# A change to a kernel

A Trainium2 kernel in raw Bass. Each change is traced through the code before it is run; then its result is given, and at the end why.

## The inputs

From the reference program:

~~~python
D_MODEL = 1024
BATCH = 1
SEQ = 256
DEPTH = 2
N_META = 16
GRID_W = 64
GLA_HEADS = 4
GLA_DK = 64
GLA_DV = 128
GLA_KEY = GLA_HEADS * GLA_DK
GLA_VAL = GLA_HEADS * GLA_DV
GLA_RANK = 16
GLA_TAU = 16.0
CHUNK = 64
ATT_HEADS = 8
ATT_KV_HEADS = 2
HEAD_DIM = 64
ATT_Q = ATT_HEADS * HEAD_DIM
ATT_KV = ATT_KV_HEADS * HEAD_DIM
Q_BLOCK = 128
ROPE_THETA = 10000.0
D_FF = 2816
EPS = 1e-6
IN_SIZES = (GLA_KEY, GLA_KEY, GLA_VAL, GLA_VAL, GLA_RANK, GLA_RANK,
            ATT_Q, ATT_KV, ATT_KV, D_MODEL, D_MODEL)
D_IN = sum(IN_SIZES)
SPLIT_POINTS = tuple(int(s) for s in np.cumsum(IN_SIZES)[:-1])
N_MIXERS = 2
N_CONV_LAYERS = (DEPTH + N_MIXERS - 1) // N_MIXERS
N_ATTN_LAYERS = DEPTH // N_MIXERS
CONV_WIDTH = 3
N_HEADS = 16
KV_LATENT = 128
N_IDX_HEADS = 8
IDX_DIM = 64
TOPK_MAX = 256
ATTN_IN_WIDTH = N_HEADS * KV_LATENT + KV_LATENT + N_IDX_HEADS * IDX_DIM + IDX_DIM + N_IDX_HEADS
N_BUCKETS = 32
MAX_DISTANCE = 128
N_GROUPS = 8
EXPERTS_PER_GROUP = 8
LN_EPS = 1e-5
def setup_inputs(seed=0):
    out = dict(first_inputs(seed))
    for name, value in second_inputs(seed + 1).items():
        if name != "x":
            out[name + "_2"] = value
    return out
def setup_inputs(seed=0):
    import zlib
    import numpy as np
    out = dict(_drawn_inputs(seed))
    spreads = {}
    factors = {'gla_gn': 3.408,
     'q_norm': 8.0,
     'k_norm': 8.0,
     'b_merge': 7.234,
     'kv_norm_g_2': 8.0,
     'kidx_ln_g_2': 6.977,
     'kidx_ln_b_2': 8.0,
     'router_bg_2': 8.0,
     'router_be_2': 8.0}
    for name, (base, spread) in spreads.items():
        noise = np.random.default_rng([zlib.crc32(name.encode()), seed]).standard_normal(out[name].shape)
        drawn = base * np.exp(spread * noise) if base else spread * noise
        out[name] = __import__('jax').numpy.asarray(drawn.astype(out[name].dtype))
    for name, factor in factors.items():
        out[name] = (out[name] * factor).astype(out[name].dtype)
    return out
~~~

## The kernel

This version passes the check below. Parts that the changes do not touch are left out, as marked.

~~~python
from contextlib import ExitStack
import numpy as np
import concourse.bass as bass
from concourse import mybir
ALU = mybir.AluOpType
# ... lines 6 to 11 stand in the diff
KD = D // P
SEQ, META = 256, 16
T = SEQ + META
TILES = [(0, 128), (128, 128), (256, 16)]
FF = 2816
NF = FF // P
# ... lines 18 to 21 left out
NH2 = 16
# ... lines 23 to 27 left out
SLOTS = 32
MORE = 16
# ... lines 30 to 37 stand in the diff
    def add(self, name, n):
        self.at[name] = (self.n, n)
        self.n += n
    def __call__(self, buf, name, rows=P):
# ... lines 42 to 114 left out
    put("first", np.tile(SLOTS * np.arange(NE), (P, 1)))
# ... lines 116 to 120 left out
        self.w13, self.w2, self.sel, self.g_full, self.xg, self.up, self.hs, self.t = w13, w2, sel, g_full, xg, up, hs, t
        self.sg, self.ht, self.y, self.ys, self.put, self.added, self.ps, self.ss = sg, ht, y, ys, put, added, ps, ss
class Steps:
    def __init__(self, eng, own):
        self.eng, self.own, self.sent, self.seen, self.last = eng, own, {}, {}, None
    def done(self, ins, sem=None):
        sem = sem or self.own
        self.sent[sem] = self.sent.get(sem, 0) + 1
        ins.then_inc(sem, 1)
        self.last = (sem, self.sent[sem])
    def settle(self):
        self.eng.wait_ge(*self.last)
    def need(self, sem, k=1):
        self.seen[sem] = self.seen.get(sem, 0) + k
        self.eng.wait_ge(sem, self.seen[sem])
def weight_plan(w):
    plan = []
    def rows(src, a=None, b=None):
        v = src.rearrange("(k p) n -> p k n", p=P)
        return v if a is None else v[:, :, a:b]
    def cols(label, src, ranges):
        def view(buf):
            n = sum(b - a for a, b in ranges)
            v = buf[:, 0:KD * n].rearrange("p (k n) -> p k n", k=KD)
            at, out = 0, []
            for a, b in ranges:
                out.append((v[:, :, at:at + b - a], rows(src, a, b)))
                at += b - a
            return out
        plan.append((label, view))
    def ffn(l, j):
        for g in range(NF // 2):
            def up(buf, g=g):
                v = buf[:, :].rearrange("p (m k n) -> p m k n", m=2, k=KD)
                return [(v[:, 0], rows(w["ffn_w_gate"][l, j], g * 256, g * 256 + 256)),
                        (v[:, 1], rows(w["ffn_w_up"][l, j], g * 256, g * 256 + 256))]
            plan.append((("up", l, j, g), up))
        for c in range(4):
            for h in range(2):
                def down(buf, c=c, h=h):
                    v = buf[:, 0:11 * 256].rearrange("p (k n) -> p k n", k=11)
                    return [(v, rows(w["ffn_w_down"][l, j][h * 11 * P:(h + 1) * 11 * P], c * 256, c * 256 + 256))]
                plan.append((("down", l, j, c, h), down))
    def tall(label, src, kk):
        def view(buf):
            return [(buf[:, 0:kk * D].rearrange("p (k n) -> p k n", k=kk), rows(src))]
# ... lines 167 to 192 left out
    for c in range(4):
        def view(buf, c=c):
            v = buf[:, :].rearrange("p (k n) -> p k n", k=NH2)
            return [(v, rows(w["attn_w_out_2"][0], 256 * c, 256 * c + 256))]
# ... lines 197 to 219 stand in the diff
            return CL(CST, name, rows)
        def small(name, rows=P):
            return SL(SM, name, rows)
        class Arena:
            def __init__(self, start=0):
                self.n = start
            def __call__(self, *shape):
                n = int(np.prod(shape))
                v = ARENA[:, self.n:self.n + n]
                self.n += n
                assert self.n <= ARENA_N, self.n
                names = "abcd"[:len(shape)]
                kw = {names[i]: shape[i] for i in range(1, len(shape))}
                return v.rearrange(f"p ({' '.join(names)}) -> p {' '.join(names)}", **kw) if kw else v
        bank_full = {e: [sem(f"bank{b}_full_{e}") for b in range(8)] for e in ("act", "dve")}
# ... lines 235 to 241 stand in the diff
        h_tile = sem("h_tile")
        sum_tile = sem("sum_tile")
        x_tile = sem("x_tile")
        sq_ready = sem("sq_ready")
        std_ready = sem("std_ready")
        xn_ready = sem("xn_ready")
        silu_ready = sem("silu_ready")
        hid_ready = sem("hid_ready")
        a2d, a2p = sem("act_result_for_dve"), sem("act_result_for_pe")
        d2a, d2p = sem("dve_result_for_act"), sem("dve_result_for_pe")
        rows_done = sem("products_from_other_rows_done")
        pv_done = sem("values_product_done")
        gla_ready = sem("decayed_keys_ready")
        tbl_row, tbl_w, tbl_r = sem("bias_row_ready"), sem("bias_table_written"), sem("bias_table_read")
        ids_ready = sem("ids_ready")
        M = []
        for l in range(2):
            M.append(MoeSignals(
                w13=[sem(f"moe{l}_w13_ready{i}") for i in range(GROUP)],
                w2=[sem(f"moe{l}_w2_ready{i}") for i in range(GROUP)],
                **{k: sem(f"moe{l}_{name}") for k, name in (
# ... lines 263 to 266 left out
        stored = sem("stored")
        plan = weight_plan(w)
# ... lines 269 to 285 stand in the diff
        QR, GA, GB, BT, AT = a(6, T), a(KD, T), a(KD, T), a(4, T), a(4, T)
        PR, PT, ST1 = a(2, T), a(2, 3, 128), a(8, 4)
        GT, BC, EL = a(4, T), a(4, T), a(4, T)
        QB, XR = Arena(a.n)(6, T), Arena(a.n + 6 * T)(6, T)
        QD, KI, KE = a(2, 2, T), a(2, 2, T), a(2, 2, T)
        KET = SQ[:, 0:6, :].rearrange("p a b -> p (a b)")[:, 0:1536].rearrange("p (a b c) -> p a b c", a=3, b=2)
        ST = a(2, 4, 256)
# ... lines 293 to 303 stand in the diff
        XTOK, XG, HS, YS, SGM, HT, PUT, PUT2 = a(2, D), a(KD, P), a(512), a(512), a(64), a(64), a(2, SEQ), a(SEQ)
        LG, E8, G8, OHG, ES, OH = a(2, 72), a(2, 8), a(8, 2), a(2, 8), a(2, 8), a(2, 2, 8)
# ... lines 306 to 323 left out
        def _(pe):
            st = Steps(pe, None)
            held = {}
            def claim(b):
                if b in held:
                    st.need(bank_free[held.pop(b)][b])
            def products(b, reader, freer, groups):
                claim(b)
                for g in groups:
                    if g is None:
                        st.done(ins, rows_done)
                        st.settle()
                        continue
                    for i, (o, l, r) in enumerate(g):
                        ins = nc.tensor.matmul(o, l, r, start=(i == 0), stop=(i == len(g) - 1))
                st.done(ins, bank_full[reader][b])
                if freer:
                    held[b] = freer
            def turns(b, reader, freer, items):
# ... lines 343 to 347 left out
                if freer:
                    held[b] = freer
            def slot(label):
                s, ready, _ = where[label]
                pe.wait_ge(w_ready[s], ready)
# ... lines 353 to 362 stand in the diff
                    st.need(sq_ready)
                    ins = nc.tensor.matmul(bank[b][:, 0:x.shape[1]], const(wgt), x, start=(k == 0),
                                           stop=(k == len(tiles) - 1))
                st.done(ins, bank_full[reader][b])
            def rms_norm():
                column_means(7, "mean_d", rows(SQ), "act")
            def layer_norm(b):
# ... lines 370 to 375 left out
                held[b] = "dve"
                column_means(b + 1, "mean_d", rows(SQ, SEQ), "act")
# ... lines 378 to 417 stand in the diff
                    products(6 + m % 2, "act", "act",
                             [[(bank[6 + m % 2][:, 0:T], v[:, k, m * P:(m + 1) * P], x) for k, x in enumerate(rows(XN))]])
                used(("gate", l, c))
            def mixer(l):
# ... lines 422 to 470 left out
                def scores(n):
                    h, t = units[n]
                    a_, nt = TILES[t]
# ... lines 474 to 484 left out
                def values(n):
                    h, t = units[n]
                    a_, nt = TILES[t]
# ... lines 488 to 513 left out
                for d in range(2):
                    g = []
                    for h in (0, 2, 1, 3):
# ... lines 517 to 519 left out
                        for t in range(2):
                            for c in range(2):
                                at = t * P + c * 64
# ... lines 523 to 550 left out
                for h in range(4):
                    hp, by_row = 64 * (h % 2), {0: [], 64: []}
                    tile = slice(h // 2 * P, h // 2 * P + P)
                    for c in range(4):
                        r0, t, at = 64 * (c % 2), c // 2, c * 64
# ... lines 556 to 596 left out
            def bias_rows():
                for h in range(NH2):
                    st.need(d2p)
                    products(h % 2, "act", "act",
                             [[(bank[h % 2][:, 0:384], const("ones", 32), BROW[0:32, h, :])]])
# ... lines 602 to 622 stand in the diff
                products(0, "dve", "dve", [[(bank[0][:, 0:SEQ], v[:, k, 0:P], x) for k, x in enumerate(xs)]])
                products(1, "dve", "dve",
                         [[(bank[1][64 * half:64 * half + 64, 0:SEQ], v[:, k, P:P + 64], x)
                           for k, x in enumerate(xs)] for half in range(2)])
# ... lines 627 to 631 left out
                for m in range(4):
                    products(3 + m, "act", "act",
                             [[(bank[3 + m][:, 0:SEQ], v[:, k, m * P:(m + 1) * P], x) for k, x in enumerate(xs)]])
                used(("d_qi",))
# ... lines 636 to 652 stand in the diff
                    hp = 64 * (h % 2)
# ... lines 654 to 665 stand in the diff
                def scores(n):
                    h, t = units[n]
                    products(n % 2, "dve", "dve",
# ... lines 669 to 689 left out
                for n in range(len(units) + 2):
# ... lines 691 to 694 left out
                    if n >= 2:
# ... lines 696 to 708 stand in the diff
                         [[(bank[0][:, t * 72:(t + 1) * 72], X2[:, k, t * P:(t + 1) * P], RW[:, k, :])
# ... lines 710 to 742 left out
                def down(b, u, i):
# ... lines 744 to 762 left out
                def group(i):
                    peeled = isinstance(i, int)
                    gather(i)
                    for u in range(GROUP):
# ... lines 767 to 773 stand in the diff
                                                   start=(k < 4), stop=(k >= 4), tile_position=(0, 32 * q))
                        ins.then_inc(m.up, 1)
# ... lines 776 to 817 left out
        def _(act):
            st = Steps(act, act_step)
            A = nc.scalar.activation
            def mark(s):
                st.settle()
                st.done(act.nop(), s)
# ... lines 824 to 854 stand in the diff
                    dst = (GA, GB)[g // 8][:, g % 8, :]
                    st.need(bank_full["act"][b])
                    at = l * 16 + g
                    st.done(A(dst, bank[b][:, 0:T], ACT.Sigmoid, bias=small("bmerge")[:, at:at + 1]),
                            bank_free["act"][b])
            def mixer(l):
# ... lines 861 to 910 left out
                for h in range(4):
                    st.need(bank_full["act"][2 + h])
# ... lines 913 to 923 stand in the diff
                    if k >= 2:
# ... lines 925 to 949 stand in the diff
                        h, t = units[n]
# ... lines 951 to 954 left out
                    if 2 <= n < len(units) + 2:
                        m, t = n - 2, units[n - 2][1]
                        copy(PT2[:, m % 2, 0:t + 1, :], 2 + m % 2,
# ... lines 958 to 964 stand in the diff
                for x in (E8, G8[:, 0:2, 0:1]):
                    st.need(d2a)
                    st.done(A(x, x, ACT.Exp), a2d)
# ... lines 968 to 972 left out
                def rows_out(b):
                    act.wait_ge(m.y, b + 1)
                    atleast(act, m.added, b)
                    A(YS[:, :], DOWN[:, :], ACT.Copy).then_inc(m.ys, 1)
                def group(i):
                    peeled = isinstance(i, int)
                    for u in range(GROUP):
                        b = GROUP * i + u
                        act.wait_ge(m.up, b + 1)
                        atleast(act, m.t, b)
                        A(HS[:, :], UP[:, :], ACT.Copy).then_inc(m.hs, 1)
# ... lines 984 to 987 left out
                        A(SGM[:, :], TURN[:, 0:64], ACT.Silu).then_inc(m.sg, 1)
                group(0)
                rows_out(GROUP * own_and_more(act, l, group) - 1)
                for b in range(4):
                    copy(YT[:, b // 2, b % 2 * 512:b % 2 * 512 + 512], b, bank[b][:, :])
            act.wait_ge(loaded, 48)
            bias_rows()
# ... lines 995 to 1001 stand in the diff
            experts(0)
# ... lines 1003 to 1008 left out
        def _(dve):
            st = Steps(dve, dve_step)
            v = nc.vector
            TT, TS, STT = v.tensor_tensor, v.tensor_scalar, v.scalar_tensor_tensor
            def mark(s):
                st.settle()
                st.done(dve.nop(), s)
            def then(ins, s=None):
                st.done(ins, s)
                st.settle()
            def bcast(x, n):
# ... lines 1020 to 1025 stand in the diff
                for k in range(KD):
                    st.done(STT(out[:, k, 0:n], H[:, k, 0:n], small(gain)[:, at + k:at + k + 1], RS[:, 0:n],
                                ALU.mult, ALU.mult), s)
            def layer_norm(b, gain, bias, i):
# ... lines 1030 to 1035 left out
                for k in range(KD):
                    at = i * KD + k
                    st.done(TS(X2[:, k, :], R2[:, k, :], small(gain)[:, at:at + 1], small(bias)[:, at:at + 1],
                               ALU.mult, ALU.add), x_tile)
            def sum_from(b, k):
                st.need(bank_full["dve"][b])
# ... lines 1042 to 1053 stand in the diff
                        st.need(bank_full["dve"][b])
                        st.done(STT(H[:, k, :], bank[b][:, 0:T], 0.5, H[:, k, :], ALU.mult, ALU.add), h_tile)
                        mark(bank_free["dve"][b])
            def mixer(l):
# ... lines 1058 to 1090 left out
                def chunks(x):
# ... lines 1092 to 1176 left out
            def convolution():
                st.done(v.memset(CV_U[:, :, 0:2], 0.0))
                for k in range(KD):
                    u, o, t0 = CV_U[:, k % 2, :], CV_V[:, k, :], CV_T[:, k % 2, :]
                    b = 3 * (k % 2)
                    w_ = [small("convk")[:, j * KD + k:j * KD + k + 1] for j in range(3)]
                    st.need(a2d)
                    st.need(bank_full["dve"][b + 2])
                    then(TT(u[:, 2:SEQ + 2], CV_C[:, k % 2, :], bank[b + 2][:, 0:SEQ], ALU.mult),
                         bank_free["dve"][b + 2])
                    mark(d2a)
                    then(TS(t0, u[:, 0:SEQ], w_[0], None, ALU.mult))
# ... lines 1189 to 1199 stand in the diff
                st.need(bank_full["dve"][1])
                st.done(v.tensor_copy(KX, bank[1][:, 0:SEQ]), d2p)
                mark(bank_free["dve"][1])
                st.need(bank_full["dve"][2])
                st.done(TS(WI, bank[2][:, 0:16].rearrange("p (a b) -> p a b", a=2), 8.0 ** -0.5, None, ALU.mult),
                        bank_free["dve"][2])
                st.need(bank_full["dve"][7])
# ... lines 1207 to 1217 stand in the diff
                    ns = P * (t + 1)
                    sc = SC[:, t, 0:ns]
                    acc = const("future").rearrange("p (a b) -> p a b", a=2)[:, t, 0:ns] if h == 0 else sc
# ... lines 1221 to 1261 left out
            def experts(l):
# ... lines 1263 to 1331 left out
                def select(i, done_before):
                    atleast(dve, m.ss, done_before)
                    atleast(dve, m.g_full, 2 * i)
                    for t in range(2):
                        TS(GS[:, t, :], const("iota"), SLC[:, t:t + 1], None, ALU.is_equal).then_inc(m.ss, 1)
# ... lines 1337 to 1341 left out
                    TS(SLC, SLC, float(-GROUP * SLOTS), None, ALU.add).then_inc(m.ss, 1)
                select(0, 0)
                def group(i):
# ... lines 1345 to 1351 left out
                    for u in range(GROUP):
# ... lines 1353 to 1355 left out
                        STT(o, ROWS[:, 0, :], PC[:, u:u + 1], ROWS[:, 2, :], ALU.is_equal, ALU.mult).then_inc(m.ps, 1)
                        atleast(dve, m.put, b)
                        STT(PUT2, ROWS[:, 1, :], PC[:, u:u + 1], ROWS[:, 3, :], ALU.is_equal, ALU.mult).then_inc(m.ps, 1)
                        dve.wait_ge(m.ps, 2 * b + 2)
                        TT(o, o, PUT2, ALU.add).then_inc(m.put, 1)
# ... lines 1361 to 1364 left out
                    TS(PC, PC, float(GROUP * SLOTS), None, ALU.add).then_inc(m.ss, 1)
# ... lines 1366 to 1370 left out
            bias_rows()
            for l in range(2):
# ... lines 1373 to 1379 stand in the diff
            layer_norm(0, "ln2g", "ln2b", 0)
            x_at["attention"] = st.sent[x_tile]
# ... lines 1382 to 1387 left out
        def _(pool):
            skew = P * 513
            pool.wait_ge(tbl_row, 1)
# ... lines 1391 to 1409 stand in the diff
            def load_w2(l, u, e):
                sp.dma_start(W2B[:, u, :].rearrange("p (k n) -> p k n", k=2),
                             w["exp_w2_2"][l][bass.ds(e, 1)].rearrange("o (k p) n -> p (o k) n", p=P)
                             ).then_inc(M[l].w2[u], 16)
            def expert_weights(l, i, own):
                for u in range(GROUP):
                    b = GROUP * i + u
                    e = b if own else sp.value_load(IDS[0:1, bass.ds(b - NE, 1)], min_val=0, max_val=NE - 1)
                    sp.wait_ge(M[l].up, b - GROUP + 1)
# ... lines 1419 to 1422 left out
            for label, view in plan:
                s, _, before = where[label]
                if view is None:
                    l = label[1]
                    sp.dma_start(RW[:, :, 0:8], w["router_wg_2"][l].rearrange("(k p) n -> p k n", p=P)
# ... lines 1428 to 1434 stand in the diff
                    if l == 0:
                        sp.wait_ge(*last_use["down", 1, 1, 3, 1])
# ... lines 1437 to 1447 left out
                if before is not None:
                    sp.wait_ge(*last_use[before])
                for dst, src in view(RING_B[s]):
                    sp.dma_start(dst, src).then_inc(w_ready[s], 16)
            sp.wait_ge(x_tile, x_at["end"])
            sp.dma_start(out_dram, X2).then_inc(stored, 16)
# ... lines 1454 to 1456 left out
def pack_smalls(x):
# ... lines 1458 to 1462 left out
    def tiles(v):
# ... lines 1464 to 1466 left out
    put("gains", tiles(x["norm_gains"]))
    put("final", tiles(x["final_norm"]))
# ... lines 1469 to 1474 left out
    put("kvg", tiles(x["kv_norm_g_2"]))
# ... lines 1476 to 1482 left out
    a, _ = s.at["gla_w"]
# ... lines 1484 to 1503 left out
~~~

## The check

Each version is built for the chip and then run in the instruction-level simulator with its race detector on. The run must end, and the outputs must be finite and agree with the reference within bounds. A version can fail by a data race, a semaphore race, a deadlock, NaN or inf, wrong values, a read of memory that it has not written, or a refusal by the build. The simulator fills memory that was never written with NaN and refuses most reads of bytes that still belong to an earlier tile.

## Change 1, to the kernel above

~~~diff
--- before.py
+++ after.py
@@ -6,6 +6,7 @@
 ACT = mybir.ActivationFunctionType
 AX = mybir.AxisListType
 F32 = mybir.dt.float32
+F32R = mybir.dt.float32r
 I32 = mybir.dt.int32
 P = 128
 D = 1024
@@ -30,8 +31,9 @@
 NBLK = NE + MORE
 GROUP = 4
 NG0, NG = NE // GROUP, NBLK // GROUP
-RING = 4
+RING = 3
 SLOT = 4096
+HIGHS, CHUNK = 3, 1408
 class Layout:
     def __init__(self):
         self.at, self.n = {}, 0
@@ -197,23 +199,59 @@
         plan.append((("d_out", c), view))
     plan.append((("moe", 1), None))
     return plan
-ARENA_N = 24300
+def chunk_plan(plan):
+    chunks = []
+    def add(label, view, k, cols):
+        chunks.append((label, k, cols, view))
+    for label, _ in plan:
+        kind = label[0]
+        if kind == "up":
+            for ft in range(2):
+                for m in range(2):
+                    add(label, lambda buf, m=m, ft=ft: buf[:, 0:SLOT].rearrange(
+                        "p (m k n) -> p m k n", m=2, k=KD)[:, m, :, ft * P:(ft + 1) * P], KD, P)
+        elif kind == "down":
+            for dt in range(2):
+                add(label, lambda buf, dt=dt: buf[:, 0:11 * 256].rearrange(
+                    "p (k n) -> p k n", k=11)[:, :, dt * P:(dt + 1) * P], 11, P)
+        elif kind == "conv":
+            for q in (1, 2, 0):
+                add(label, lambda buf, q=q: buf[:, 0:KD * 384].rearrange(
+                    "p (k n) -> p k n", k=KD)[:, :, q * P:(q + 1) * P], KD, P)
+        elif kind in ("convout", "d_q"):
+            for m in range(4):
+                add(label, lambda buf, m=m: buf[:, 0:SLOT].rearrange(
+                    "p (k n) -> p k n", k=KD)[:, :, m * P:(m + 1) * P], KD, P)
+        elif kind == "d_out":
+            for m in range(2):
+                for h in range(2):
+                    add(label, lambda buf, m=m, h=h: buf[:, 0:SLOT].rearrange(
+                        "p (k n) -> p k n", k=NH2)[:, KD * h:KD * h + KD, m * P:(m + 1) * P], KD, P)
+    return chunks
+ARENA_N = 24200
 def build_model(nc, w, cst_dram, small_dram, h0_dram, table_dram, out_dram):
     CL, SL = const_layout(), small_layout()
     with ExitStack() as ctx:
-        def sb(name, shape, dt=F32):
+        twins = {}
+        def sb(name, shape, dt=F32, twin=False):
+            if twin:
+                with nc.sbuf_tensor(name + "_rounded", shape, F32R) as t:
+                    twins[name] = t
             return ctx.enter_context(nc.sbuf_tensor(name, shape, dt))
+        def rounded(view):
+            return bass.AP(tensor=twins[view.tensor.name], offset=view.offset, ap=view.ap)
         def sem(name):
             return ctx.enter_context(nc.semaphore(name))
         CST, SM = sb("CST", [P, CL.n]), sb("SM", [P, SL.n])
         H = sb("H", [P, KD, T])
-        XN = sb("XN", [P, KD, T])
-        SQ = sb("SQ", [P, KD, T])
+        XN = sb("XN", [P, KD, T], twin=True)
+        SQ = sb("SQ", [P, KD, T], twin=True)
         RS = sb("RS", [P, T])
         RW = sb("RW", [P, KD, 72])
         IDS = sb("IDS", [1, MORE + 1], I32)
-        RING_B = [sb(f"wring{i}", [P, SLOT]) for i in range(RING)]
-        ARENA = sb("ARENA", [P, ARENA_N])
+        RING_B = [sb(f"wring{i}", [P, SLOT], twin=True) for i in range(RING)]
+        RING_B.append(sb("wring3", [P, HIGHS * CHUNK], twin=True))
+        ARENA = sb("ARENA", [P, ARENA_N], twin=True)
         bank = [ctx.enter_context(nc.psum_tensor(f"bank{i}", [P, 512], F32)) for i in range(8)]
         X2, R2 = H[:, :, 0:SEQ], XN[:, :, 0:SEQ]
         def const(name, rows=P):
@@ -235,7 +273,10 @@
         bank_free = {e: [sem(f"bank{b}_free_{e}") for b in range(8)] for e in ("act", "dve")}
         act_step, dve_step = sem("act_step"), sem("dve_step")
         w_ready = [sem(f"w_ready{i}") for i in range(RING)]
-        half_used = sem("down_half_used")
+        half_used = sem("half_sum_done")
+        wh_ready, wl_ready = sem("weights_high_ready"), sem("weights_low_ready")
+        x_made, xh_ready, xl_ready = sem("split_input_ready"), sem("input_high_ready"), sem("input_low_ready")
+        xa_ready, o_made = sem("attention_input_high_ready"), sem("head_output_ready")
         x_at = {}
         loaded = sem("loaded")
         rw_ready = sem("router_weights_ready")
@@ -269,17 +310,25 @@
         where, count, owner, n = {}, [0] * RING, [None] * RING, 0
         for label, view in plan:
             if view is None:
-                where[label] = (0, 0, list(owner))
+                where[label] = (0, 0, owner + [before_it])
                 n, owner = 0, [None] * RING
                 continue
             s = n % RING
             n += 1
             count[s] += 16 * len(view(RING_B[s]))
             where[label] = (s, count[s], owner[s])
-            owner[s] = label
+            owner[s] = before_it = label
+        chunks = chunk_plan(plan)
+        def chunk_views(c):
+            label, k, n, view = chunks[c]
+            at = c % HIGHS * CHUNK
+            high = RING_B[RING][:, at:at + k * n].rearrange("p (k n) -> p k n", k=k)
+            return view(RING_B[where[label][0]]), high
+        chunk_use = {}
         last_use = {}
         a = Arena()
         HID, SG = a(NF, T), a(2, T)
+        HIDH = Arena(a.n)(NF, T)
         BROW, BBUF = a(NH2, 384), a(NH2, 384)
         a = Arena()
         QK, VA, RA, LR, VB = a(4, T), a(3, 512), a(4, T), a(T), a(3, 128)
@@ -293,11 +342,13 @@
         ATT, ATM, DEC = a(2, 8, 64), a(2, 64), a(4, 4)
         S2 = SQ[:, 0:6, :]
         a = Arena()
-        CV_C, CV_U, CV_T, CV_V = a(2, SEQ), a(2, SEQ + 2), a(2, SEQ), a(KD, SEQ)
+        CV_C, CV_U, CV_T, CV_V, CV_H = a(2, SEQ), a(2, SEQ + 2), a(2, SEQ), a(KD, SEQ), a(KD, SEQ)
         a = Arena()
         CK, CKN, CKT, KX, KN2, WI = a(SEQ), a(SEQ), a(2, P), a(SEQ), a(SEQ), a(2, 8)
         QI, Q2, O2 = a(4, SEQ), a(NH2, SEQ), a(NH2, SEQ)
-        SC, WK, MSK = a(2, SEQ), a(2, SEQ), a(2, SEQ)
+        MSK = a(2, SEQ)
+        SC, WK = Arena(a.n)(2, SEQ), Arena(a.n + 2 * SEQ)(2, SEQ)
+        O2H = a(NH2, SEQ)
         BIAS0, BIAS1 = a(NH2, P), a(NH2, SEQ)
         RL, LG2, PR2, PT2, M8, ST2 = a(2, SEQ), a(2, SEQ), a(2, SEQ), a(2, 2, P), a(8), a(8, 4)
         a = Arena()
@@ -353,10 +404,35 @@
                 return RING_B[s]
             def used(label):
                 last_use[label] = st.last
+            progress = {"chunk": 0}
+            def split_sum(o, tiles, start=True, stop=True, before=None):
+                c = progress["chunk"]
+                progress["chunk"] += 1
+                low, high = chunk_views(c)
+                pe.wait_ge(wl_ready, c + 1)
+                for k, (xh, xl) in enumerate(tiles):
+                    if before:
+                        before(k)
+                    for j, (a_, x) in enumerate(((low, xh), (high, xl), (high, xh))):
+                        ins = nc.tensor.matmul(o, rounded(a_[:, k, :]), rounded(x),
+                                               start=(start and k == 0 and j == 0),
+                                               stop=(stop and k == len(tiles) - 1 and j == 2))
+                return ins
+            def chunk_done(ins, s):
+                st.done(ins, s)
+                chunk_use[progress["chunk"] - 1] = st.last
+                last_use[chunks[progress["chunk"] - 1][0]] = st.last
+            def split_products(b, reader, tiles):
+                claim(b)
+                n = tiles[0][0].shape[1]
+                chunk_done(split_sum(bank[b][:, 0:n], tiles), bank_full[reader][b])
+                held[b] = reader
             def cols_of(label, n):
                 return slot(label)[:, 0:KD * n].rearrange("p (k n) -> p k n", k=KD)
             def rows(x, n=T):
                 return [x[:, k, 0:n] for k in range(KD)]
+            def pairs(high, low, n, m=T):
+                return [(high[:, k, 0:m], low[:, k, 0:m]) for k in range(n)]
             def column_means(b, wgt, tiles, reader):
                 claim(b)
                 for k, x in enumerate(tiles):
@@ -378,40 +454,31 @@
                 st.need(x_tile, KD)
             def ffn(l, j):
                 rms_norm()
-                for g in range(NF // 2):
-                    v = slot(("up", l, j, g))[:, :].rearrange("p (m k n) -> p m k n", m=2, k=KD)
-                    for ft in range(2):
-                        pair = 2 * ((2 * g + ft) % 2)
-                        if 2 * g + ft >= 2:
-                            st.need(hid_ready)
-                        for m, e in ((0, "act"), (1, "dve")):
-                            claim(pair + m)
-                            for k in range(KD):
-                                if g == 0 and ft == 0 and m == 0:
-                                    st.need(xn_ready)
-                                ins = nc.tensor.matmul(bank[pair + m][:, 0:T], v[:, m, k, ft * P:(ft + 1) * P],
-                                                       XN[:, k, :], start=(k == 0), stop=(k == KD - 1))
-                            st.done(ins, bank_full[e][pair + m])
-                    used(("up", l, j, g))
+                tiles = pairs(SQ, XN, KD)
+                for f in range(NF):
+                    pair = 2 * (f % 2)
+                    if f >= 2:
+                        st.need(hid_ready)
+                    for m, e in ((0, "act"), (1, "dve")):
+                        claim(pair + m)
+                        ins = split_sum(bank[pair + m][:, 0:T], tiles,
+                                        before=(lambda k: st.need(xn_ready)) if f == 0 and m == 0 else None)
+                        chunk_done(ins, bank_full[e][pair + m])
+                tiles = pairs(HIDH, HID, NF)
                 for c in range(4):
                     for h in range(2):
-                        v = slot(("down", l, j, c, h))[:, 0:11 * 256].rearrange("p (k n) -> p k n", k=11)
                         for dt in range(2):
                             b = (4 if c % 2 == 0 else 0) + dt
                             if h == 0:
                                 claim(b)
-                            for f in range(11):
-                                if c == 0 and dt == 0 and h * 11 + f >= NF - 2:
-                                    st.need(hid_ready)
-                                ins = nc.tensor.matmul(bank[b][:, 0:T], v[:, f, dt * P:(dt + 1) * P],
-                                                       HID[:, h * 11 + f, :], start=(h == 0 and f == 0),
-                                                       stop=(h == 1 and f == 10))
+                            last_hidden = lambda f: st.need(hid_ready) if f >= 9 else None
+                            ins = split_sum(bank[b][:, 0:T], tiles[h * 11:h * 11 + 11], start=(h == 0), stop=(h == 1),
+                                            before=last_hidden if (c, h, dt) == (0, 1, 0) else None)
                             if h == 1:
-                                st.done(ins, bank_full["dve"][b])
+                                chunk_done(ins, bank_full["dve"][b])
                                 held[b] = "dve"
-                            elif dt == 1:
-                                st.done(ins, half_used)
-                        used(("down", l, j, c, h))
+                            else:
+                                chunk_done(ins, half_used)
             def gate_block(l, c):
                 v = cols_of(("gate", l, c), 512)
                 for m in range(4):
@@ -602,21 +669,12 @@
             def convolution():
                 st.need(x_tile, KD)
                 for k in range(KD):
-                    v = cols_of(("conv", k), 384)
                     for q, e in ((1, "act"), (2, "dve"), (0, "dve")):
-                        b = 3 * (k % 2) + q
-                        products(b, e, e, [[(bank[b][:, 0:SEQ], v[:, kk, q * P:(q + 1) * P], x)
-                                            for kk, x in enumerate(rows(X2, SEQ))]])
-                    used(("conv", k))
+                        split_products(3 * (k % 2) + q, e, pairs(SQ, XN, KD, SEQ))
                 st.need(d2p, KD)
                 for c in range(2):
-                    v = cols_of(("convout", c), 512)
                     for m in range(4):
-                        b = (6, 7)[m % 2]
-                        products(b, "dve", "dve",
-                                 [[(bank[b][:, 0:SEQ], v[:, kk, m * P:(m + 1) * P], x)
-                                   for kk, x in enumerate(rows(CV_V, SEQ))]])
-                    used(("convout", c))
+                        split_products(6 + m % 2, "dve", pairs(CV_H, CV_V, KD, SEQ))
             def attention():
                 v = cols_of(("d_idx",), 200)
                 xs = rows(X2, SEQ)
@@ -636,17 +694,14 @@
                 st.need(d2p)
                 products(7, "dve", "dve", [[(bank[7][:, 0:SEQ], const("mean64"), KX)]])
                 st.need(a2p)
-                products(0, "act", None, [[(bank[0][:, 0:SEQ], const("mean128"), SQ[:, 0, 0:SEQ])]])
+                products(0, "act", None, [[(bank[0][:, 0:SEQ], const("mean128"), LG2[:, 0, :])]])
                 st.need(a2p)
-                products(1, "act", None, [[(bank[1][:, 0:SEQ], const("mean64"), SQ[:, 1, 0:SEQ])]])
+                products(1, "act", None, [[(bank[1][:, 0:SEQ], const("mean64"), LG2[:, 1, :])]])
                 st.need(d2p)
                 turns(2, "act", "act", [(bank[2][:, t * P:(t + 1) * P], CKN[:, t * P:(t + 1) * P]) for t in range(2)])
-                for c in range(2):
-                    v = cols_of(("d_q", c), 512)
-                    for m in range(4):
-                        products(3 + m, "act", "act",
-                                 [[(bank[3 + m][:, 0:SEQ], v[:, k, m * P:(m + 1) * P], x) for k, x in enumerate(xs)]])
-                    used(("d_q", c))
+                st.need(xl_ready)
+                for q in range(8):
+                    split_products(3 + q % 4, "act", pairs(SQ, XN, KD, SEQ))
                 st.need(d2p)
                 for n in range(16):
                     t, h = n // 8, n % 8
@@ -654,12 +709,8 @@
                     products(n % 2, "act", "dve",
                              [[(bank[n % 2][:, 0:P * (t + 1)], QI[hp:hp + 64, h // 2, t * P:(t + 1) * P],
                                 KN2[hp:hp + 64, 0:P * (t + 1)])]])
-                for c in range(2, 4):
-                    v = cols_of(("d_q", c), 512)
-                    for m in range(4):
-                        products(3 + m, "act", "act",
-                                 [[(bank[3 + m][:, 0:SEQ], v[:, k, m * P:(m + 1) * P], x) for k, x in enumerate(xs)]])
-                    used(("d_q", c))
+                for q in range(8):
+                    split_products(3 + q % 4, "act", pairs(SQ, XN, KD, SEQ))
                 for b in range(2, 7):
                     claim(b)
                 units = [(h, t) for h in range(NH2) for t in range(2)]
@@ -696,13 +747,15 @@
                         values(n - 2)
                 for b in (4, 5):
                     claim(b)
+                st.need(xl_ready, NH2)
+                tiles = pairs(O2H, O2, NH2, SEQ)
                 for c in range(4):
-                    v = slot(("d_out", c))[:, :].rearrange("p (k n) -> p k n", k=NH2)
                     for m in range(2):
                         b = 6 + m
-                        products(b, "dve", "dve",
-                                 [[(bank[b][:, 0:SEQ], v[:, q, m * P:(m + 1) * P], O2[:, q, :]) for q in range(NH2)]])
-                    used(("d_out", c))
+                        claim(b)
+                        chunk_done(split_sum(bank[b][:, 0:SEQ], tiles[0:KD], stop=False), half_used)
+                        chunk_done(split_sum(bank[b][:, 0:SEQ], tiles[KD:], start=False), bank_full["dve"][b])
+                        held[b] = "dve"
             def experts(l):
                 pe.wait_ge(rw_ready, 32 * (l + 1))
                 products(0, "dve", "dve",
@@ -767,7 +820,7 @@
                         b = GROUP * i + u
                         pe.wait_ge(m.w13[u], 32 * (i + 1))
                         atleast(pe, m.hs, b)
-                        v = RING_B[u][:, :].rearrange("p (k n) -> p k n", k=KD)
+                        v = RING_B[u][:, 0:SLOT].rearrange("p (k n) -> p k n", k=KD)
                         for k in range(KD):
                             q = k % 4
                             ins = nc.tensor.matmul(UP[32 * q:32 * q + 32, :], XG[:, k, u * 32:u * 32 + 32], v[:, k, :],
@@ -824,31 +877,58 @@
             def copy(out, b, view, s=None):
                 st.need(bank_full["act"][b])
                 st.done(A(out, view, ACT.Copy), s or bank_free["act"][b])
-            def squares(first=False):
+            progress = {"chunk": 0}
+            def high_part():
+                c = progress["chunk"]
+                progress["chunk"] += 1
+                s, ready, _ = where[chunks[c][0]]
+                act.wait_ge(w_ready[s], ready)
+                if c >= HIGHS:
+                    act.wait_ge(*chunk_use[c - HIGHS])
+                w_, high = chunk_views(c)
+                st.done(A(rounded(high), w_, ACT.Copy), wh_ready)
+            def square(k, first=False):
+                if not first:
+                    st.need(h_tile)
+                st.done(A(SQ[:, k, :], H[:, k, :], ACT.Square), sq_ready)
+            def split_input(x, n=T):
                 for k in range(KD):
-                    if not first:
-                        st.need(h_tile)
-                    st.done(A(SQ[:, k, :], H[:, k, :], ACT.Square), sq_ready)
+                    st.need(x_made)
+                    st.done(A(rounded(SQ[:, k, 0:n]), x[:, k, 0:n], ACT.Copy), xh_ready)
             def deviation(out, b, eps, n, s):
                 st.need(bank_full["act"][b])
                 st.done(A(out, bank[b][:, 0:n], ACT.Sqrt, bias=const(eps)), s)
             def rms_norm(first=False):
-                squares(first)
+                if first:
+                    for k in range(KD):
+                        square(k, True)
                 deviation(RS[:, :], 7, "eps_rms", T, std_ready)
             def layer_norm(b):
                 st.need(d2a)
                 for k in range(KD):
                     st.done(A(SQ[:, k, 0:SEQ], R2[:, k, :], ACT.Square), sq_ready)
                 deviation(RS[:, 0:SEQ], b + 1, "eps_ln", SEQ, std_ready)
-            def ffn(first=False):
+            def ffn(first=False, dense_next=False):
                 rms_norm(first)
+                split_input(XN)
+                if first:
+                    for _ in range(HIGHS):
+                        high_part()
                 for f in range(NF):
                     pair = 2 * (f % 2)
                     if f >= 2:
                         st.need(hid_ready)
                     st.need(bank_full["act"][pair])
                     st.done(A(SG[:, f % 2, :], bank[pair][:, 0:T], ACT.Silu), silu_ready)
+                    high_part()
+                    high_part()
                 st.need(hid_ready, 2)
+                for j in range(16):
+                    if j < 13 or dense_next:
+                        high_part()
+                    if j >= 3 and (j - 1) % 4 >= 2:
+                        square((j - 1) // 4 * 2 + (j - 1) % 4 - 2)
+                square(KD - 1)
             def gate_block(l, c):
                 for m in range(4):
                     b, g = 6 + m % 2, c * 4 + m
@@ -913,11 +993,16 @@
                     st.done(A(SQ[:, h, :], bank[2 + h][:, 0:T], ACT.Square), sq_ready)
                 for h in range(4):
                     deviation(SQ[:, 4 + h, :], (0, 1, 6, 7)[h], "eps_rms", T, a2d)
+                for _ in range(HIGHS):
+                    high_part()
+                for k in range(KD):
+                    square(k)
             def bias_rows():
                 for h in range(NH2):
                     copy(BBUF[:, h, :], h % 2, bank[h % 2][:, 0:384])
                 mark(tbl_row)
             def convolution():
+                split_input(H, SEQ)
                 for k in range(KD):
                     b = 3 * (k % 2) + 1
                     st.need(bank_full["act"][b])
@@ -925,25 +1010,35 @@
                         st.need(d2a)
                     st.done(A(CV_C[:, k % 2, :], bank[b][:, 0:SEQ], ACT.Copy), bank_free["act"][b])
                     mark(a2d)
+                    for _ in range(3):
+                        high_part()
                 st.need(d2a, 2)
+                for _ in range(5):
+                    high_part()
             def attention():
+                st.need(x_made)
+                st.done(A(rounded(SQ[:, :, 0:SEQ]), X2, ACT.Copy), xa_ready)
                 st.need(d2a)
-                st.done(A(SQ[:, 0, 0:SEQ], CK, ACT.Square), a2p)
+                st.done(A(LG2[:, 0, :], CK, ACT.Square), a2p)
                 for m in range(4):
                     copy(QI[:, m, :], 3 + m, bank[3 + m][:, 0:SEQ])
                 st.need(d2a)
-                st.done(A(SQ[:, 1, 0:SEQ], KX, ACT.Square), a2p)
-                deviation(SQ[:, 0, 0:SEQ], 0, "eps_rms", SEQ, a2d)
-                deviation(SQ[:, 1, 0:SEQ], 1, "eps_ln", SEQ, a2d)
+                st.done(A(LG2[:, 1, :], KX, ACT.Square), a2p)
+                deviation(LG2[:, 0, :], 0, "eps_rms", SEQ, a2d)
+                deviation(LG2[:, 1, :], 1, "eps_ln", SEQ, a2d)
                 copy(CKT, 2, bank[2][:, 0:SEQ].rearrange("p (a b) -> p a b", a=2))
+                for _ in range(HIGHS):
+                    high_part()
                 for m in range(8):
                     copy(Q2[:, m, :], 3 + m % 4, bank[3 + m % 4][:, 0:SEQ])
+                    high_part()
                 for n in range(16):
                     ns = P * (n // 8 + 1)
                     st.need(bank_full["act"][n % 2])
                     st.done(A(RL[:, n % 2, 0:ns], bank[n % 2][:, 0:ns], ACT.Relu, scale=0.125), a2d)
                 for m in range(8, 16):
                     copy(Q2[:, m, :], 3 + m % 4, bank[3 + m % 4][:, 0:SEQ])
+                    high_part()
                 units = [(h, t) for h in range(NH2) for t in range(2)]
                 for n in range(len(units) + 3):
                     if n < len(units):
@@ -958,7 +1053,13 @@
                              bank[2 + m % 2][:, 0:P * (t + 1)].rearrange("p (a b) -> p a b", b=P), a2p)
                     if n >= 3 and units[n - 3][1] == 1:
                         h = units[n - 3][0]
-                        copy(O2[:, h, :], 4 + h % 2, bank[4 + h % 2][:, 0:SEQ])
+                        st.need(bank_full["act"][4 + h % 2])
+                        st.done(A(O2[:, h, :], bank[4 + h % 2][:, 0:SEQ], ACT.Copy))
+                        st.done(A(rounded(O2H[:, h, :]), bank[4 + h % 2][:, 0:SEQ], ACT.Copy),
+                                bank_free["act"][4 + h % 2])
+                        mark(o_made)
+                for _ in range(13):
+                    high_part()
             def experts(l):
                 for q in range(4):
                     copy(XTOK[:, q // 2, (q % 2) * 512:(q % 2) * 512 + 512], 4 + q, bank[4 + q][:, :])
@@ -995,7 +1096,7 @@
             for l in range(2):
                 ffn(first=(l == 0))
                 mixer(l)
-                ffn()
+                ffn(dense_next=True)
             rms_norm()
             convolution()
             layer_norm(0)
@@ -1020,6 +1121,17 @@
                 return x.unsqueeze(1).to_broadcast([x.shape[0], n, x.shape[1]])
             def inner(x, n):
                 return x.unsqueeze(2).to_broadcast([x.shape[0], x.shape[1], n])
+            def normed_and_split(gain, at, out, s, n=T):
+                st.need(std_ready)
+                then(v.reciprocal(RS[:, 0:n], RS[:, 0:n]))
+                for k in range(KD + 1):
+                    if k < KD:
+                        st.done(STT(out[:, k, 0:n], H[:, k, 0:n], small(gain)[:, at + k:at + k + 1], RS[:, 0:n],
+                                    ALU.mult, ALU.mult), x_made)
+                    if k > 0:
+                        st.need(xh_ready)
+                        st.done(TT(rounded(XN[:, k - 1, 0:n]), out[:, k - 1, 0:n], SQ[:, k - 1, 0:n],
+                                   ALU.subtract), s)
             def normed(gain, at, out, s, n=T):
                 st.need(std_ready)
                 then(v.reciprocal(RS[:, 0:n], RS[:, 0:n]))
@@ -1042,12 +1154,14 @@
                 st.done(STT(R2[:, k, :], X2[:, k, :], ALPHA, bank[b][:, 0:SEQ], ALU.mult, ALU.add), sum_tile)
                 mark(bank_free["dve"][b])
             def ffn(l, j):
-                normed("gains", (l * 3 + 2 * j) * KD, XN, xn_ready)
+                normed_and_split("gains", (l * 3 + 2 * j) * KD, XN, xn_ready)
                 for f in range(NF):
                     b = 2 * (f % 2) + 1
                     st.need(silu_ready)
                     st.need(bank_full["dve"][b])
-                    st.done(TT(HID[:, f, :], SG[:, f % 2, :], bank[b][:, 0:T], ALU.mult), hid_ready)
+                    st.done(TT(HID[:, f, :], SG[:, f % 2, :], bank[b][:, 0:T], ALU.mult))
+                    then(TT(rounded(HIDH[:, f, :]), SG[:, f % 2, :], bank[b][:, 0:T], ALU.mult))
+                    st.done(TT(rounded(HID[:, f, :]), HID[:, f, :], HIDH[:, f, :], ALU.subtract), hid_ready)
                 for c in range(4):
                     for dt in range(2):
                         b, k = (4 if c % 2 == 0 else 0) + dt, 2 * c + dt
@@ -1189,11 +1303,13 @@
                     then(STT(t0, u[:, 1:SEQ + 1], w_[1], t0, ALU.mult, ALU.add))
                     then(STT(t0, u[:, 2:SEQ + 2], w_[2], t0, ALU.mult, ALU.add))
                     st.need(bank_full["dve"][b])
-                    st.done(TT(o, t0, bank[b][:, 0:SEQ], ALU.mult), d2p)
-                    mark(bank_free["dve"][b])
+                    st.done(TT(o, t0, bank[b][:, 0:SEQ], ALU.mult))
+                    then(TT(rounded(CV_H[:, k, :]), t0, bank[b][:, 0:SEQ], ALU.mult), bank_free["dve"][b])
+                    st.done(TT(rounded(o), o, CV_H[:, k, :], ALU.subtract), d2p)
                 for k in range(KD):
                     sum_from(6 + k % 2, k)
             def attention():
+                mark(x_made)
                 st.need(bank_full["dve"][0])
                 st.done(v.tensor_copy(CK, bank[0][:, 0:SEQ]), d2a)
                 mark(bank_free["dve"][0])
@@ -1207,11 +1323,11 @@
                 st.done(TT(KX, KX, bank[7][:, 0:SEQ], ALU.subtract), d2a)
                 mark(bank_free["dve"][7])
                 st.need(a2d)
-                then(v.reciprocal(SQ[:, 0, 0:SEQ], SQ[:, 0, 0:SEQ]))
-                st.done(STT(CKN, CK, small("kvg"), SQ[:, 0, 0:SEQ], ALU.mult, ALU.mult), d2p)
+                then(v.reciprocal(LG2[:, 0, :], LG2[:, 0, :]))
+                st.done(STT(CKN, CK, small("kvg"), LG2[:, 0, :], ALU.mult, ALU.mult), d2p)
                 st.need(a2d)
-                then(v.reciprocal(SQ[:, 1, 0:SEQ], SQ[:, 1, 0:SEQ]))
-                then(TT(KN2, KX, SQ[:, 1, 0:SEQ], ALU.mult))
+                then(v.reciprocal(LG2[:, 1, :], LG2[:, 1, :]))
+                then(TT(KN2, KX, LG2[:, 1, :], ALU.mult))
                 st.done(TS(KN2, KN2, small("kig"), small("kib"), ALU.mult, ALU.add), d2p)
                 for n in range(16):
                     t, h = n // 8, n % 8
@@ -1373,7 +1489,7 @@
                 ffn(l, 0)
                 mixer(l)
                 ffn(l, 1)
-            normed("final", 0, H, x_tile, SEQ)
+            normed_and_split("final", 0, H, x_tile, SEQ)
             convolution()
             layer_norm(0, "ln1g", "ln1b", 0)
             experts(0)
@@ -1391,19 +1507,36 @@
             pool.dma_start(table_dram[:, 0:skew].rearrange("h (p x) -> p h x", x=513)[:, :, 0:384], BBUF
                            ).then_inc(tbl_w, 16)
             pool.wait_ge(tbl_w, 16)
+            st = Steps(pool, None)
+            def low_parts(first, n):
+                for c in range(first, first + n):
+                    low, high = chunk_views(c)
+                    pool.wait_ge(wh_ready, c + 1)
+                    st.done(nc.gpsimd.tensor_tensor(rounded(low), low, high, ALU.subtract), wl_ready)
+            n_q, n_out = (len([c for c in chunks if c[0][0] == kind]) for kind in ("d_q", "d_out"))
+            at = len(chunks) - n_q - n_out
+            low_parts(0, at)
             pool.wait_ge(x_tile, x_at["attention"])
             for h in range(0, NH2, 4):
                 for t, dst in ((0, BIAS0), (1, BIAS1)):
                     n = P * (t + 1)
                     src = table_dram[h:h + 4, 0:P * 512].rearrange("h (p x) -> p h x", x=512)
                     pool.dma_start(dst[:, h:h + 4, :], src[:, :, 255 - P * t:255 - P * t + n]).then_inc(tbl_r, 16)
+            st.need(xa_ready)
+            st.done(nc.gpsimd.tensor_tensor(rounded(R2), X2, SQ[:, :, 0:SEQ], ALU.subtract), xl_ready)
+            low_parts(at, n_q + HIGHS)
+            for h in range(NH2):
+                st.need(o_made)
+                st.done(nc.gpsimd.tensor_tensor(rounded(O2[:, h, :]), O2[:, h, :], O2H[:, h, :], ALU.subtract),
+                        xl_ready)
+            low_parts(at + n_q + HIGHS, n_out - HIGHS)
         @block.sync
         def _(sp):
             sp.dma_start(CST[:, :], cst_dram).then_inc(loaded, 16)
             sp.dma_start(SM[:, :], small_dram).then_inc(loaded, 16)
             sp.dma_start(H[:, :, :], h0_dram).then_inc(loaded, 16)
             def load_w13(l, u, e):
-                v = RING_B[u][:, :].rearrange("p (k m n) -> p k m n", k=KD, m=2)
+                v = RING_B[u][:, 0:SLOT].rearrange("p (k m n) -> p k m n", k=KD, m=2)
                 for j, name in enumerate(("exp_w1_2", "exp_w3_2")):
                     sp.dma_start(v[:, :, j, :], w[name][l][bass.ds(e, 1)].rearrange("o (k p) n -> p (o k) n", p=P)
                                  ).then_inc(M[l].w13[u], 16)
@@ -1428,7 +1561,7 @@
                                  ).then_inc(rw_ready, 16)
                     sp.dma_start(RW[:, :, 8:72], w["router_we_2"][l].rearrange("(k p) n -> p k n", p=P)
                                  ).then_inc(rw_ready, 16)
-                    first = {where[x][0]: x for x in before}
+                    first = before
                     for u in range(GROUP):
                         sp.wait_ge(*last_use[first[u]])
                         load_w13(l, u, u)
~~~

### Trace

1. Hunks in order:
- F32R; RING 4→3; HIGHS=3, CHUNK=1408.
- `chunk_plan`; ARENA_N 24300→24200; `twin=True` and `rounded`; `wring3`.
- New semaphores; `where`, `chunk_views`, `chunk_use`.
- HIDH over BROW/BBUF; CV_H added; O2H over SC/WK.
- PE: `split_sum` in ffn, convolution, d_q, d_out; LG2 replaces SQ for attention statistics; expert view cut to SLOT.
- ACT: `high_part`, `split_input`, squares moved.
- DVE: `normed_and_split`, split HID and CV.
- Pool: `low_parts`, R2 and O2 lows.
- SP: `first = before`.

2. Space. The ring was 4·16384 = 65536 bytes; it is now 3·16384 + 3·1408·4 = 66048. ARENA falls from 97200 to 96800. Net growth is 112 bytes per partition. Each twin leaves its context before the same-shaped tensor is entered, so it takes no extra space and names the same bytes. Arenas:
- ffn: 6528 + 5984 = 12512.
- Mixer: AT ends at 12528, KE at 20400, ST at 22448, DEC at 23616.
- Attention: O2 ends at 10512, MSK at 11024, O2H at 15120, BIAS1 at 21264, ST2 at 23352.

All are below 24200. The expert arena is partly left out.

3. Do chunk order and PE order agree? Up goes ft then m, which is f then m. Down goes c, h, dt. Conv goes q = 1, 2, 0. d_out goes m then h. Each agrees. One ffn has 44 + 16 = 60 chunks. Total: 240 + 32 conv, then 16 + 16 attention.

4. ACT count. First ffn: 3 + 44 + 13 = 60. Mixer: +3. `dense_next` ffn: 44 + 16, reaching 123, three ahead. Next ffn: 44 + 13 gives 180; mixer gives 183; then 243. Conv: 24 + 5 gives 272. Attention: 3 + 8 + 8 + 13 = 32, ending at 304. Pool: at = 272, then 19, then 13. All counts close.

5. Can the rotation deadlock? At f=0 ACT has made highs 0, 1, 2. After Silu it makes 3 and 4, needing chunks 0 and 1 consumed; PE has their inputs. At f=10 it makes 23 and 24, needing 20 and 21. At f=21 it makes 45 and 46, needing 42 and 43. In down, step j makes local chunk 3+j and needs j. Its DMA slot needs a label three back, ending by j-2. The j=13 prefetch of the next up needs down(2,1), local chunk 11. No cycle. Mixer labels now rotate through three slots; its `used` lines are left out, and no printed line holds four labels.

6. Weight order. ACT waits `w_ready` and `chunk_use[c - HIGHS]`; pool waits `wh_ready` c+1 and overwrites the low part; PE waits `wl_ready` c+1. Slot reuse waits `last_use`, set by the last chunk's final matmul. The Trainium skill states that matmuls complete in program order, so one increment covers the sum. ACT and pool reads precede it through the chain.

7. Split input. DVE writes XN[k] with `x_made`; ACT rounds it into SQ[k] with `xh_ready`; DVE then subtracts in place. Squares in SQ are consumed before `deviation` passes bank 7. PE takes `xn_ready` once per k in its first chunk. Counts are 8 for each of four ffns and the final norm, plus one attention mark, matching ACT's needs.

8. Moved squares. The j test hits 3, 4, 7, 8, 11, 12, 15, giving k=0..6, then k=7. ACT took every `hid_ready` first, so PE has stopped reading high SQ. k=0 needs the sum from local chunk 2, while the highs reach chunk 6. The mixer's eight squares feed the following ffn's norm, so no norm gets a double set.

9. HIDH overlay. Could DVE overwrite BBUF during the table DMA? Pool's first `low_parts` stands after `pool.wait_ge(tbl_w, 16)`, and DVE's first HIDH write needs chunk products gated by `wl_ready`. That closes it. Later mixer writes follow the final down sums on DVE, or `square(KD - 1)` on ACT.

10. Hidden products. HID and HIDH both increment `dve_step`; `then` waits the later count, so both landed before the subtraction. `hid_ready` follows both PSUM reads. In conv, o increments `dve_step` but the settle is on `bank_free`, set by CV_H. Is o visible? The Trainium skill says VectorE is strict FIFO and that an intervening op removes the stale read; CV_H is that op and is awaited. The memset of CV_U[:, :, 0:2] already reaches its k=0 reader in the same way. ACT's O2, O2H, mark sequence likewise rests on strict FIFO.

11. Attention. SQ holds high X2 until d_q ends; LG2 takes the statistics, and its square, matmul, deviation and reciprocal are chained. Pool writes R2 after `xa_ready`, which follows `mark(x_made)` after the layer norm. PE takes one `xl_ready`, then 16 more. Pool gets through chunk 290 before the O2 lows: ACT makes those 19 highs before the head loop. The last 13 follow `o_made` on both sides. SC/WK under O2H: the mask lines are left out; DVE's queue puts selection before the head loop.

12. Expert buffers. u=3 uses `wring3`, 4224 columns for 4096, and waits `before_it`, convout or d_out, whose last chunk ends all high reads. Slots 0..2 use their owners. ACT's next high writes follow the experts.

13. CV_H ends at 5636, where CV_V ended at 3588. W2 loads for layer 0 stand on SP behind its waits for `first`, convout among them, and for the last down. XTOK through OH occupies 5232; W2B's place is left out, and no printed line shows an overlap.

14. Operands: pool uses SBUF only; f32r operands are each written under their twin name; outputs are fp32, at most 272 columns in one bank. Products low·high, high·low, high·high keep nearly full precision.

15. The riskiest access is HIDH over BBUF, closed by `tbl_w` before `low_parts`. Left-out W2B placement and the three-slot mixer remain as residual risk. The forecast is a pass.

Verdict before the run: it passes the check (chance of passing: 75 in 100).

### Result

The version read memory that it had not written, or went out of bounds.

~~~text
RuntimeError: Attempt to read data for sbuf tensor SQ (id: 12) accessed memory that's potentially conflicting with
  - SQ_rounded (line 238, 
~~~

## Trying a fix

The message, cut after "line 238,", refuses a read through `SQ` of bytes last written as `SQ_rounded`. Twins share addresses, but the memory check tells their names apart. In the first ffn, ACT's `split_input` writes `rounded(SQ[:, k, 0:n])` and increments `xh_ready`. DVE's `normed_and_split` waits for it, then passes plain `SQ[:, k - 1, 0:n]` as the subtrahend. That new line sets the fault off; the order of events is right, the name is not. A repair has to read each high part under the name that wrote it. Renaming the operand keeps the rounded write that the matmuls read. The same slip stands in the subtractions of `HIDH`, `CV_H`, `high`, high `X2` in `SQ`, and `O2H`. The minuends were last written as fp32 and keep their names.

~~~diff
--- before.py
+++ after.py
@@ -1131,5 +1131,5 @@
                     if k > 0:
                         st.need(xh_ready)
-                        st.done(TT(rounded(XN[:, k - 1, 0:n]), out[:, k - 1, 0:n], SQ[:, k - 1, 0:n],
+                        st.done(TT(rounded(XN[:, k - 1, 0:n]), out[:, k - 1, 0:n], rounded(SQ[:, k - 1, 0:n]),
                                    ALU.subtract), s)
             def normed(gain, at, out, s, n=T):
@@ -1162,5 +1162,5 @@
                     st.done(TT(HID[:, f, :], SG[:, f % 2, :], bank[b][:, 0:T], ALU.mult))
                     then(TT(rounded(HIDH[:, f, :]), SG[:, f % 2, :], bank[b][:, 0:T], ALU.mult))
-                    st.done(TT(rounded(HID[:, f, :]), HID[:, f, :], HIDH[:, f, :], ALU.subtract), hid_ready)
+                    st.done(TT(rounded(HID[:, f, :]), HID[:, f, :], rounded(HIDH[:, f, :]), ALU.subtract), hid_ready)
                 for c in range(4):
                     for dt in range(2):
@@ -1306,5 +1306,5 @@
                     st.done(TT(o, t0, bank[b][:, 0:SEQ], ALU.mult))
                     then(TT(rounded(CV_H[:, k, :]), t0, bank[b][:, 0:SEQ], ALU.mult), bank_free["dve"][b])
-                    st.done(TT(rounded(o), o, CV_H[:, k, :], ALU.subtract), d2p)
+                    st.done(TT(rounded(o), o, rounded(CV_H[:, k, :]), ALU.subtract), d2p)
                 for k in range(KD):
                     sum_from(6 + k % 2, k)
@@ -1513,5 +1513,5 @@
                     low, high = chunk_views(c)
                     pool.wait_ge(wh_ready, c + 1)
-                    st.done(nc.gpsimd.tensor_tensor(rounded(low), low, high, ALU.subtract), wl_ready)
+                    st.done(nc.gpsimd.tensor_tensor(rounded(low), low, rounded(high), ALU.subtract), wl_ready)
             n_q, n_out = (len([c for c in chunks if c[0][0] == kind]) for kind in ("d_q", "d_out"))
             at = len(chunks) - n_q - n_out
@@ -1524,9 +1524,9 @@
                     pool.dma_start(dst[:, h:h + 4, :], src[:, :, 255 - P * t:255 - P * t + n]).then_inc(tbl_r, 16)
             st.need(xa_ready)
-            st.done(nc.gpsimd.tensor_tensor(rounded(R2), X2, SQ[:, :, 0:SEQ], ALU.subtract), xl_ready)
+            st.done(nc.gpsimd.tensor_tensor(rounded(R2), X2, rounded(SQ[:, :, 0:SEQ]), ALU.subtract), xl_ready)
             low_parts(at, n_q + HIGHS)
             for h in range(NH2):
                 st.need(o_made)
-                st.done(nc.gpsimd.tensor_tensor(rounded(O2[:, h, :]), O2[:, h, :], O2H[:, h, :], ALU.subtract),
+                st.done(nc.gpsimd.tensor_tensor(rounded(O2[:, h, :]), O2[:, h, :], rounded(O2H[:, h, :]), ALU.subtract),
                         xl_ready)
             low_parts(at + n_q + HIGHS, n_out - HIGHS)
~~~

All six subtractions now read high parts under the twin that wrote them; printed PE operands already do. Addresses, counts, semaphores and space stay the same. The new risk is an fp32 minuend beside a float32r subtrahend on DVE and Pool, which the build might refuse. The first fault stopped the run early, so a race or a stale twin read in left-out mixer lines may still show. A pass is more likely than not. Chance of passing: 77 in 100.

The patched version passed the check.

The run confirms that the checker accepts the six subtractions reading high parts under their twins, and that the build accepts an fp32 minuend beside a float32r subtrahend. The hunks beyond the first were not tested alone, and the patched version was not run on a chip. The patch only quiets the check: names and operand dtype change, while the bytes read, their order and the waits stay the same. It gives up no overlap and no part of the change; the printed lines show no other place to mend.

## Why change 1 failed

The deciding rule comes from the check and the message: most reads must use the name under which the bytes were last written. Before the change each buffer had a single name. Views such as `R2`, and the overlaid `Arena` regions, were slices of one tensor, so sharing bytes raised no question of ownership.

The semaphores already order write before read at these lines, so the fault is not a race. By the code a chip has no tensor names to object to, so this failure would not harm it.

On a chip. Only the checker objects to this; by the code and the pages no harm to the result on a chip follows (not run).

The trace in hindsight. Step 14 stopped short: "f32r operands are each written under their twin name" is true of the matmul operands, which `split_sum` reads through `rounded`, but the step did not set the plain reads of the subtractions against the same writes. Step 15 ranked the risks wrongly: it named HIDH over BBUF as the riskiest access and forecast a pass, without listing reads of rounded bytes under plain names. That overlap does not exist: `HID` and `SG` end at 6528 and `HIDH` at 12512, while `BROW` runs from 6528 to 12672 and `BBUF` starts only there. Step 1 and step 9 carry the same mistake; `HIDH` lies over `BROW` alone. Step 7 had stood at the failing line and passed over it: it followed the semaphores and never compared the name of the write with the name of the read.

Step 2 already noted that a twin "names the same bytes", and the check says that most reads of bytes still belonging to an earlier tile are refused. Those facts with the two lines gave the failure on every schedule.

Steps 6, 10 and 11 passed over the same mismatch at the other five subtractions. The printed space sums and chunk counts hold on recount, and the patched version passed with all of them unchanged.

To carry over. When a change puts two named tensors on the same bytes, list for each read, vector and Pool operands as well as matmul operands, the name used by the last write; a semaphore that orders the two does not satisfy the simulator's ownership check.
